# A change to a kernel

A Trainium2 kernel in raw Bass. Each change is traced through the code before it is run; then its result is given, and at the end why.

## The inputs

From the reference program:

~~~python
D_MODEL = 1024
BATCH = 1
SEQ = 512
DEPTH = 2
GRID_W = 64
CTX_LEN = 256
CONV_W = 512
CONV_K = 31
CONV_GROUPS = 8
RWKV_W = D_MODEL - CONV_W
HEAD = 64
N_HEADS = RWKV_W // HEAD
DECAY_RANK = 64
ICLR_RANK = 64
GATE_RANK = 160
SHIFT_K = 3
CONV_IN = 2 * CONV_W
RWKV_IN = 3 * RWKV_W + DECAY_RANK + ICLR_RANK + GATE_RANK
IN_COLS = CONV_IN + RWKV_IN
D_FF = -(-8 * D_MODEL // (3 * 256)) * 256
RMS_EPS = 1e-6
LN_EPS = 1e-5
GN_EPS = 64e-5
DECAY_SCALE = 0.606531
DEPTH_2 = 1
HEAD_DIM = 64
GQA_HEADS = 8
GQA_KV_HEADS = 2
GQA_GROUP = GQA_HEADS // GQA_KV_HEADS
DIFF_HEADS = 4
DIFF_V_DIM = 2 * HEAD_DIM
MIX_WIDTH = GQA_HEADS * HEAD_DIM + DIFF_HEADS * DIFF_V_DIM
A_Q_COLS = GQA_HEADS * HEAD_DIM
A_KV_COLS = GQA_KV_HEADS * HEAD_DIM
B_QK_COLS = DIFF_HEADS * 2 * HEAD_DIM
B_V_COLS = DIFF_HEADS * DIFF_V_DIM
QKV_COLS = A_Q_COLS + 2 * A_KV_COLS + 2 * B_QK_COLS + B_V_COLS
Q_BLOCK = 128
ROPE_THETA = 10000.0
N_EXPERTS = 32
TOP_K = 4
D_FF_2 = D_MODEL
SWIGLU_LIMIT = 7.0
def setup_inputs(seed=0):
    out = dict(first_inputs(seed))
    for name, value in second_inputs(seed + 1).items():
        if name != "x":
            out[name + "_2"] = value
    return out
def setup_inputs(seed=0):
    import zlib
    import numpy as np
    out = dict(_drawn_inputs(seed))
    spreads = {}
    factors = {'norm1_g': 3.325,
     'norm2_g': 4.054,
     'conv_b': 4.714,
     'cnorm_g': 6.199,
     'cnorm_b': 6.209,
     'decay_up': 3.767,
     'gn_g': 7.01,
     'gn_b': 6.611,
     'g_attn_2': 4.298,
     'gqa_q_norm_2': 8.0,
     'gqa_k_norm_2': 8.0,
     'diff_lambda_2': 2.799,
     'diff_subln_2': 3.944,
     'b_router_2': 17.981,
     'b_in_2': 8.0,
     'b_out_2': 25.687,
     'g_ffn_2': 2.785}
    for name, (base, spread) in spreads.items():
        noise = np.random.default_rng([zlib.crc32(name.encode()), seed]).standard_normal(out[name].shape)
        drawn = base * np.exp(spread * noise) if base else spread * noise
        out[name] = __import__('jax').numpy.asarray(drawn.astype(out[name].dtype))
    for name, factor in factors.items():
        out[name] = (out[name] * factor).astype(out[name].dtype)
    return out
~~~

## The kernel

This version passes the check below. Parts that the changes do not touch are left out, as marked.

~~~python
import numpy as np
from contextlib import ExitStack, contextmanager
# ... lines 3 to 9 stand in the diff
P = 128
DM = 1024
KT = DM // P
SEQ, CTX = 512, 256
GRID_W, GRID_R = 64, 8
GAP = 15
XO = CTX + GAP
W = XO + SEQ
TAPS = 31
PADW = GAP + W + GAP
FT = 22
RING = 4
SLOT = 2048
C = 64
CS, XS = CTX // C, SEQ // C
DECAY = 0.606531
LEVELS = (2, 4, 8, 16, 32)
KEYS = CTX + SEQ
TK, TQ = KEYS // P, SEQ // P
# ... lines 29 to 34 stand in the diff
LAMBDA_INIT = 0.8 - 0.6 * float(np.exp(0.0))
LAYER_VECS = [("ada_b", 48), ("norm1", 8), ("norm2", 8), ("k_k", 4), ("k_a", 4), ("r_k", 4), ("gn_g", 4),
              ("gn_b", 4), ("conv_b", 4), ("cn_g", 4), ("cn_b", 4), ("conv_w", 4 * TAPS), ("shift_w", 48)]
# ... lines 38 to 56 left out
class Counts:
    def __init__(self):
        self.seen, self.turn, self.per = {}, None, {}
    def value(self, sem, n):
        return n if self.turn is None else self.turn * self.per[sem] + n
    def next(self, sem, more=1):
        self.seen[sem] = self.seen.get(sem, 0) + more
        return self.value(sem, self.seen[sem])
    def skip(self, sem, more=1):
        self.seen[sem] = self.seen.get(sem, 0) + more
    @contextmanager
    def loop(self, eng, loops, per):
        start = dict(self.seen)
        self.per = per
        if len(loops) == 1:
            with eng.Fori(0, loops[0]) as e:
                self.turn = e
                yield e, e
                self.turn = None
        else:
            with eng.Fori(0, loops[0]) as r:
                with eng.Fori(0, loops[1]) as e:
                    self.turn = r * loops[1] + e
                    yield self.turn, e
                    self.turn = None
        turns = int(np.prod(loops))
        for sem in set(self.seen) | set(per):
            n = self.seen.get(sem, 0) - start.get(sem, 0)
            assert n == per.get(sem, 0), (sem, n, per.get(sem, 0))
            self.seen[sem] = start.get(sem, 0) + n * turns
class Results:
# ... lines 88 to 90 left out
    def pair(self, owner):
        self.n[owner] += 1
        self.tile += 1
        return (self.tile - 1) % 4
    def place(self, owner):
        j = self.pair(owner)
        stands = self.last.get(j, (None, 0))
        self.last[j] = (owner, self.n[owner])
        return (j,) + stands
# ... lines 100 to 113 left out
    for i, (name, owner) in enumerate(names):
# ... lines 115 to 118 left out
class Chunk:
# ... lines 120 to 124 left out
    def owner(self, name, g):
# ... lines 126 to 129 left out
    def count(self, name, g):
        _, o, n = self.plan[name, g]
        return self.number(o, n)
def recurrence_turns(w, eng, banks, per, emit_ctx):
    base = banks.n
    for turns, first, last in ((CS, (0, CTX - C), (XO, XO + SEQ - C)), (XS, (XO, XO + SEQ - C), None)):
# ... lines 136 to 149 left out
    for name, b, owner in names:
# ... lines 151 to 153 left out
EPLAN, EPLAN_N = expert_plan()
class Turn:
# ... lines 156 to 158 left out
    def count(self, name, before=False):
        _, o, n = EPLAN[name]
        return self.i * EPLAN_N[o] + (self.base[o] + n - (EPLAN_N[o] if before else 0))
    def stands(self, name):
# ... lines 163 to 168 left out
        return [(o, self.count(user, before)) for o, (_, user, before) in need.items()]
def build(nc, ins, out):
    ctx = ExitStack()
# ... lines 172 to 190 stand in the diff
        zoff = 20 * W
        zp = work[:, zoff:zoff + 4 * PADW].rearrange("p (k w) -> p k w", k=4)
        scr = work[:, zoff + 4 * PADW:zoff + 4 * PADW + 4 * W].rearrange("p (k w) -> p k w", k=4)
        toff = zoff + 4 * PADW + 4 * W
        tmp = work[:, toff:toff + 2 * (W + 2)].rearrange("p (k w) -> p k w", k=2)
# ... lines 196 to 201 stand in the diff
        at = [0]
        def carve(n):
            at[0] += n
            assert at[0] <= work.shape[1], at[0]
            return work[:, at[0] - n:at[0]]
        con2 = carve(NC2)
        q_buf = carve(8 * SEQ).rearrange("p (k c) -> p k c", k=8)
        k_buf = carve(6 * KEYS).rearrange("p (k c) -> p k c", k=6)
        v_buf = carve(TK * 640).rearrange("p (t c) -> p t c", t=TK)
        pt_buf = carve(2 * TK * SEQ).rearrange("p (b t q) -> p b t q", b=2, t=TK)
        sq_buf = work[:, at[0] - 2 * TK * SEQ:at[0] - 2 * TK * SEQ + 6 * KEYS].rearrange("p (k c) -> p k c", k=6)
        prob = carve(4 * KEYS).rearrange("p (b c) -> p b c", b=4)
        neg_max, row_sum, row_inv = carve(64), carve(64), carve(64)
        lam = sb("lam", 8)
        rope_tmp = carve(SEQ)
        at[0] = NC2
        htok = carve(TQ * DM).rearrange("p (t c) -> p t c", t=TQ)
        y_acc = carve(KT * SEQ).rearrange("p (k c) -> p k c", k=KT)
# ... lines 220 to 228 stand in the diff
        gates = carve(TQ * EC).rearrange("p (t c) -> p t c", t=TQ)
        picked = carve(TQ * NE).rearrange("p (t c) -> p t c", t=TQ)
        logit = carve(TQ * NE).rearrange("p (t c) -> p t c", t=TQ)
        top8 = carve(TQ * 8).rearrange("p (t c) -> p t c", t=TQ)
        idx8 = carve(TQ * 8).rearrange("p (t c) -> p t c", t=TQ)
        idxf = carve(TQ * 8).rearrange("p (t c) -> p t c", t=TQ)
        expv = carve(TQ * 4).rearrange("p (t c) -> p t c", t=TQ)
# ... lines 236 to 238 left out
        psum = ctx.enter_context(nc.psum_tensor("psum", [P, 8 * 512], F32))[:, :].rearrange("p (b c) -> p b c", b=8)
# ... lines 240 to 245 left out
        def C2(name):
            o, c = C2OFF[name]
            return con2[:, o:o + c]
# ... lines 249 to 253 left out
        slot_loaded = [sem(f"slot_loaded{i}") for i in range(RING)]
        slot_used = sem("slot_used")
        ready = {o: sem(f"product_ready_{o}") for o in ("dve", "act")}
        freed = {o: sem(f"product_read_{o}") for o in ("dve", "act")}
        dve_chain = sem("dve_chain")
# ... lines 259 to 265 left out
        h_ready = sem("h_ready")
# ... lines 267 to 300 left out
        sel_ready = sem("sel_ready")
        gate_ready = sem("gate_ready")
        glu_ready = sem("glu_ready")
        sig_ready = sem("sig_ready")
# ... lines 305 to 310 stand in the diff
        fin_log = sem("fin_log")
        fin_std = sem("fin_std")
# ... lines 313 to 321 left out
        def parts(with_ctx):
            return ((xs, 0), (cs, 1)) if with_ctx else ((xs, 0),)
# ... lines 324 to 327 left out
        def halves(j):
            return psum[:, 2 * j, :], psum[:, 2 * j + 1, 0:CTX]
# ... lines 330 to 362 left out
        def _(sp):
# ... lines 364 to 378 left out
            def expert_weights(e, turn, late):
                for j in range(EXPERT_SLOTS):
                    sp.wait_ge(slot_used, turn * EXPERT_SLOTS + (MIX_SLOTS + j + 1 - RING + late))
                    if j < KT:
                        src = ins["w_in"][bass.ds(e, 1), P * j:P * j + P, :].rearrange("o p c -> (o p) c")
                        dst = ring[:, j % RING, :]
                    else:
                        f = 2 * P * (j - KT)
                        src = ins["w_out"][bass.ds(e, 1), f:f + 2 * P, :].rearrange("o (f p) c -> (o p) f c", p=P)
                        dst = ring[:, j % RING, :].rearrange("p (f c) -> p f c", f=2)
# ... lines 389 to 408 left out
        def _(pe):
# ... lines 410 to 413 left out
            def matmul(*args, **kwargs):
                mm = pe.matmul(*args, **kwargs)
                if used_up[0]:
                    mm.then_inc(slot_used, used_up[0])
                    used_up[0] = 0
                return mm
            def take_slot():
                n = slot[0]
                slot[0] += 1
                pe.wait_ge(slot_loaded[n % RING], 16 * (n // RING + 1))
                return ring[:, n % RING, :]
            def product(owner, terms, with_ctx=True, rows=P, used=0, with_x=True):
                j, stands, n_stands = banks.place(owner)
                if stands:
                    pe.wait_ge(freed[stands], n_stands)
                px, pc = halves(j)
                n = len(terms)
                for i, (lhs, rhs) in enumerate(terms):
                    if with_x:
                        mm = matmul(px[0:rows], lhs, xs(rhs), start=(i == 0), stop=(i == n - 1))
                if with_ctx:
                    for i, (lhs, rhs) in enumerate(terms):
                        mm = matmul(pc[0:rows], lhs, cs(rhs), start=(i == 0), stop=(i == n - 1))
                mm.then_inc(ready[owner], 1)
                used_up[0] += used
# ... lines 439 to 594 left out
            def mix_out(gup, with_ctx):
# ... lines 596 to 599 left out
                for t in range(4):
                    j, stands, n_stands = banks.place("dve")
                    if stands:
                        pe.wait_ge(freed[stands], n_stands)
                    for f, b in parts(with_ctx):
                        dst = halves(j)[b]
# ... lines 606 to 609 left out
            def output_projection(with_ctx):
                pe.wait_ge(freed["dve"], banks.n["dve"])
                pe.wait_ge(conv_done, w.next(conv_done, 4))
                for t in range(4):
                    wt = take_slot().rearrange("p (k c) -> p k c", k=KT)
                    for h in range(2):
                        product("dve", [(wt[:, k, 128 * h:128 * h + 128], ht[:, k, :]) for k in range(KT)], with_ctx, used=h)
            def output_projection_2():
                pe.wait_ge(attended, w.next(attended))
                pe.wait_ge(freed["act"], banks.n["act"])
                for t in range(4):
# ... lines 621 to 633 stand in the diff
                    for h in range(2):
                        j, stands, n_stands = banks.place("dve")
                        if stands:
                            pe.wait_ge(freed[stands], n_stands)
                        px, pc = halves(j)
                        dsts = ((px, CTX, 768), (pc, 0, CTX))[:2 if with_ctx else 1]
                        for dst, a, b in dsts:
                            for k in range(FT):
                                mm = matmul(dst, parts[k // 8][:, k % 8, 128 * h:128 * h + 128], act_ff[:, k, a:b],
                                               start=(k == 0), stop=(k == FT - 1))
                                if h and dst is dsts[-1][0] and k in (7, 15):
                                    mm.then_inc(slot_used, 1)
                        mm.then_inc(ready["dve"], 1)
                        used_up[0] += h
# ... lines 648 to 668 left out
            def qkv():
                pe.wait_ge(h_ready, w.next(h_ready, KT))
                for cols, used in ((256, 1), (256, 1), (128, 1)):
                    wt = take_slot().rearrange("p (k c) -> p k c", k=KT)
                    for t in range(TK):
                        j, stands, n_stands = banks.place("act")
                        if stands:
                            pe.wait_ge(freed[stands], n_stands)
# ... lines 677 to 681 left out
                for t in range(7):
                    wt = take_slot().rearrange("p (k c) -> p k c", k=KT)
# ... lines 684 to 686 left out
                for t in range(6):
                    pe.wait_ge(head_sq, w.next(head_sq))
                    j, stands, n_stands = banks.place("act")
# ... lines 690 to 695 left out
                for t in range(14):
                    if t < 6:
                        pe.wait_ge(qk_normed, w.next(qk_normed))
                    j, stands, n_stands = banks.place("dve")
                    if stands:
                        pe.wait_ge(freed[stands], n_stands)
                    src = k_buf[:, t, CTX:KEYS] if t < 2 else q_buf[:, t - 2, :] if t < 10 else k_buf[:, t - 8, CTX:KEYS]
                    matmul(psum[:, 2 * j, :], C2("rot"), src, start=True, stop=True).then_inc(ready["dve"], 1)
            def attention():
                pe.wait_ge(roped, w.next(roped, 14))
                pending = []
                def turn_over(n):
                    pe.wait_ge(prob_ready, w.next(prob_ready))
                    j, stands, n_stands = banks.place("act")
# ... lines 710 to 715 left out
                def weigh(head):
                    pe.wait_ge(freed["act"], banks.n["act"])
                    j, stands, n_stands = banks.place("act")
# ... lines 719 to 726 left out
                for n, (head, qt, maps) in enumerate(GROUPS):
                    for kind, tile, key, r in maps:
                        j, stands, n_stands = banks.place("act")
# ... lines 730 to 741 left out
                for t in range(4):
                    pe.wait_ge(head_sq, w.next(head_sq))
                    j, stands, n_stands = banks.place("act")
# ... lines 745 to 747 left out
            def routing():
                pe.wait_ge(h_ready, w.next(h_ready, KT))
                misc = take_slot()
                for t in range(TQ):
                    j, stands, n_stands = banks.place("dve")
                    if stands:
                        pe.wait_ge(freed[stands], n_stands)
# ... lines 755 to 758 left out
                for t in range(TQ):
                    j, stands, n_stands = banks.place("act")
                    if stands:
                        pe.wait_ge(freed[stands], n_stands)
# ... lines 763 to 766 left out
                for t in range(TQ + 1):
                    j, stands, n_stands = banks.place("dve")
                    if stands:
                        pe.wait_ge(freed[stands], n_stands)
# ... lines 771 to 774 left out
                j, stands, n_stands = banks.place("dve")
                if stands:
                    pe.wait_ge(freed[stands], n_stands)
# ... lines 778 to 781 left out
                for k in range(KT):
                    j, stands, n_stands = banks.place("dve")
                    if stands:
                        pe.wait_ge(freed[stands], n_stands)
                    mm = matmul(psum[:, 2 * j, :], misc[0:NE, 256 + P * k:256 + P * k + P], gate_t[0:NE, :], start=True, stop=True)
                    mm.then_inc(ready["dve"], 1)
                used_up[0] += 1
# ... lines 789 to 791 left out
            def gather():
                for k in range(KT):
                    for t in range(TQ):
# ... lines 795 to 806 stand in the diff
                    def slot_of_turn():
                        n = n_slot[0]
                        n_slot[0] += 1
                        pe.wait_ge(slot_loaded[n % RING], i * (16 * EXPERT_SLOTS // RING) + (loads[n % RING] + 16 * (n // RING + 1)))
                        return ring[:, n % RING, :]
                    pe.wait_ge(freed["act"], turn.count("gather", True))
                    for o, n in turn.stands("hidden"):
                        pe.wait_ge(freed[o], n)
                    for k in range(KT):
                        wt = slot_of_turn()
# ... lines 817 to 819 left out
                        if k < KT - 1:
                            used_up[0] += 1
                    mm.then_inc(ready["dve"], 1)
                    used_up[0] += 1
                    pe.wait_ge(sel_ready, w.next(sel_ready))
                    for o, n in turn.stands("gather"):
# ... lines 826 to 836 stand in the diff
                    for t in range(TQ):
                        mm = pe.transpose(psum[:, 4, P * t:P * t + P], sel_gate[:, t, :], ident)
                    mm.then_inc(ready["dve"], 1)
                    pe.wait_ge(act_ready, w.next(act_ready))
                    for o, n in turn.stands("expert_out"):
                        pe.wait_ge(freed[o], n)
                    for h in range(4):
                        wt = slot_of_turn().rearrange("p (f c) -> p f c", f=2)
# ... lines 845 to 850 left out
                    assert used_up[0] == 1
                for o in ("dve", "act"):
                    banks.n[o] += int(np.prod(loops)) * EPLAN_N[o]
            def first_gather():
                pe.wait_ge(sel_ready, w.next(sel_ready))
                gather()
                banks.n["act"] += 1
# ... lines 858 to 868 stand in the diff
                banks.last = {}
            mean_square(True)
# ... lines 871 to 883 left out
            with pe.If_eq(over, 1):
                pe.wait_ge(cleared, w.next(cleared))
# ... lines 886 to 897 left out
        def _(dve):
            w = Counts()
            banks = Results()
            tt, ts, stt = dve.tensor_tensor, dve.tensor_scalar, dve.scalar_tensor_tensor
# ... lines 902 to 948 left out
            def token_shift(layer):
                for n in range(16):
# ... lines 951 to 953 left out
                    dst = (rkv[:, n, :] if n < 12 else lo[:, n - 12, :])[0:rows]
# ... lines 955 to 1010 left out
            def recurrence(layer):
# ... lines 1012 to 1049 left out
                for t, col, next_col, emit in recurrence_turns(w, dve, banks, per, layer == 0):
# ... lines 1051 to 1088 left out
                    for g in range(2 if emit else 0):
# ... lines 1090 to 1092 left out
                        dve.wait_ge(freed["dve"], t.count("y", g))
# ... lines 1094 to 1098 left out
                    dve.wait_ge(freed["dve"], t.count("s", 1))
# ... lines 1100 to 1122 left out
            def add_gated(gate, layer, with_ctx, permuted):
                for k in range(KT):
# ... lines 1125 to 1132 left out
                    if with_ctx:
                        c = cs(xt[:, k, :])
                        ins = stt(c, pc, mod[layer % 2][:, gate, k, 1:2], c, ALU.mult, ALU.add)
# ... lines 1136 to 1156 stand in the diff
            dve.wait_ge(consts_in, 32)
            dve.memset(xt[:, :, CTX:XO], 0.0).then_inc(dve_chain, 1)
            dve.wait_ge(dve_chain, w.next(dve_chain))
            dve.memset(rs, 1.0).then_inc(dve_chain, 1)
# ... lines 1161 to 1164 left out
            for layer in range(2):
                updated()
                if layer == 0:
# ... lines 1168 to 1173 stand in the diff
                modulation(layer + 1)
                group_norm(0, layer == 0)
                key_norm(layer)
                dve.memset(ht[:, 4:8, :], 0.0)
# ... lines 1178 to 1180 left out
                group_norm(4, layer == 0)
                mix_out(layer)
# ... lines 1183 to 1189 stand in the diff
            def lambdas():
                v = C2("lam").rearrange("p (a b c) -> p a b c", a=2, b=2)
# ... lines 1192 to 1194 left out
                dve.tensor_reduce(lam[:, 0:2], prod, AX_X, ALU.add).then_inc(lam_ready, 1)
                dve.wait_ge(lam_ready, w.next(lam_ready))
                dve.wait_ge(lam_exp, w.next(lam_exp))
                stt(lam[:, 4:5], lam[:, 3:4], -LAMBDA_INIT, lam[:, 2:3], ALU.add, ALU.subtract).then_inc(dve_chain, 1)
                dve.wait_ge(dve_chain, w.next(dve_chain))
                ts(lam[:, 5:6], V("subln"), 1.0 - LAMBDA_INIT, None, ALU.mult).then_inc(dve_chain, 1)
                dve.wait_ge(dve_chain, w.next(dve_chain))
            def norm_and_rope():
# ... lines 1203 to 1206 left out
                for t in range(6):
                    dve.wait_ge(gstd, w.next(gstd))
                    dst, a = (k_buf[:, t, :], 0) if t < 2 else (q_buf[:, t - 2, :], CTX)
                    stt(dst, dst, V("k_norm" if t < 2 else "q_norm"), sq_buf[:, t, a:KEYS], ALU.mult, ALU.mult).then_inc(qk_normed, 1)
                dve.wait_ge(qk_normed, w.next(qk_normed, 6))
                for t in range(14):
                    j = banks.pair("dve")
                    dve.wait_ge(ready["dve"], banks.n["dve"])
                    dst = k_buf[:, t, CTX:KEYS] if t < 2 else q_buf[:, t - 2, :] if t < 10 else k_buf[:, t - 8, CTX:KEYS]
                    tt(rope_tmp, psum[:, 2 * j, :], C2("sin"), ALU.mult).then_inc(freed["dve"], 1)
                    tt(dst, dst, C2("cos"), ALU.mult).then_inc(dve_chain, 1)
                    dve.wait_ge(dve_chain, w.next(dve_chain))
                    tt(dst, dst, rope_tmp, ALU.add).then_inc(roped, 1)
                    dve.wait_ge(roped, w.next(roped))
            def attention():
                numbers, n_map = [], 0
                def finish(n):
                    nums, first = numbers[n]
# ... lines 1225 to 1227 left out
                    dve.reciprocal(row_inv[:, first:first + m], row_sum[:, first:first + m]).then_inc(dve_chain, 1)
                    dve.wait_ge(dve_chain, w.next(dve_chain))
                    if m == 1:
                        ts(a, a, row_inv[:, first:first + 1], None, ALU.mult).then_inc(prob_ready, 1)
# ... lines 1232 to 1234 left out
                    tt(row_inv[:, first + 1:first + 2], row_inv[:, first + 1:first + 2], lam[:, 4:5], ALU.mult).then_inc(dve_chain, 1)
# ... lines 1236 to 1268 left out
            def routing():
# ... lines 1270 to 1295 left out
                for t in range(TQ):
                    g = gates[:, t, 0:NE]
                    for j in range(TOPK):
                        ts(hot, iota[:, 0:NE], idxf[:, t, j:j + 1], None, ALU.is_equal).then_inc(dve_chain, 1)
# ... lines 1300 to 1304 left out
                    ts(g, g, einv[:, t:t + 1], None, ALU.mult).then_inc(dve_chain, 1)
# ... lines 1306 to 1315 left out
                ts(rank[:, :, 0:NE], rank[:, :, 0:NE], 1.0, None, ALU.subtract).then_inc(dve_chain, 1)
# ... lines 1317 to 1323 left out
                dve.tensor_reduce(esum[:, 0:1], psum[:, 2 * j, 0:NE], AX_X, ALU.max).then_inc(freed["dve"], 1)
                dve.wait_ge(freed["dve"], banks.n["dve"])
                ts(flag[:, 0:1].bitcast(mybir.dt.int32), esum[:, 0:1], float(CAP), None, ALU.is_gt).then_inc(rank_ready, 1)
# ... lines 1327 to 1336 left out
            def select(dst, col, gated, sem):
                for t in range(TQ):
                    ins = ts(dst[:, t, :], C2("iota"), rank[:, t, bass.ds(col, 1)], gates[:, t, bass.ds(col, 1)] if gated else None,
# ... lines 1340 to 1351 stand in the diff
                    bias = C2("b_in")
                    for dst, b, c in ((glu, 0, 0), (lin, 2, KT)):
                        bc = bias[:, bass.ds(e * 16 + c, KT)].rearrange("p (k c) -> p k c", c=1).to_broadcast([P, KT, P])
                        ins = tt(dst.rearrange("p (k c) -> p k c", k=KT), psum[:, b:b + 2, :].rearrange("p b (k c) -> p (b k) c", c=P), bc, ALU.add)
                    ins.then_inc(freed["dve"], 1)
                    dve.wait_ge(freed["dve"], turn.count("hidden"))
                    ts(glu, glu, LIMIT, None, ALU.min).then_inc(glu_ready, 1)
                    dve.wait_ge(glu_ready, w.next(glu_ready))
                    ts(lin, lin, LIMIT, -LIMIT, ALU.min, ALU.max).then_inc(dve_chain, 1)
# ... lines 1361 to 1363 left out
                    dve.wait_ge(sig_ready, w.next(sig_ready))
                    tt(sig, sig, lin, ALU.mult).then_inc(act_ready, 1)
                    dve.wait_ge(act_ready, w.next(act_ready))
                    for k in range(KT):
# ... lines 1368 to 1378 stand in the diff
                    tt(y_acc[:, k, :], y_acc[:, k, :], psum[:, k % 4, :], ALU.add).then_inc(freed["dve"], 1)
                    if k == KT - 1:
# ... lines 1381 to 1389 left out
            attention()
            add_gated(2, 2, False, False)
# ... lines 1392 to 1398 stand in the diff
            select(sel, 0, False, sel_ready)
            banks.n["act"] += 1
            dve.wait_ge(freed["act"], banks.n["act"])
            experts([NE], 0)
            last_add()
# ... lines 1404 to 1410 stand in the diff
            for k in range(KT):
                x = xs(xt[:, k, :])
# ... lines 1413 to 1415 left out
            tt(xs(ht), xs(xt), xs(xt), ALU.mult).then_inc(fin_sq, 1)
            dve.wait_ge(fin_std, 1)
            for k in range(KT):
                stt(xs(xt[:, k, :]), xs(xt[:, k, :]), V("final2", k), xs(rs), ALU.mult, ALU.mult).then_inc(fin_x, 1)
# ... lines 1420 to 1423 left out
        def _(act):
# ... lines 1425 to 1439 left out
            def norm(shift, layer, with_ctx, final=False):
# ... lines 1441 to 1452 left out
                for k in range(0 if final else KT):
# ... lines 1454 to 1456 left out
                    ins.then_inc(h_ready, 1)
# ... lines 1458 to 1468 left out
            def raw_columns(layer):
                for n in range(16):
# ... lines 1471 to 1476 left out
                    dst = tmp[0:rows, n % 2, 1:1 + W]
# ... lines 1478 to 1564 left out
            def feed_forward(with_ctx):
                for t in range(FT // 2):
                    for h in range(2):
                        n = 2 * t + h
                        j = banks.pair("act")
                        act.wait_ge(ready["act"], banks.n["act"])
                        px, pc = halves(j)
                        if n >= 4:
                            act.wait_ge(freed["dve"], banks.n["dve"] + h - 3)
                        s = silu_ff[:, n % 4, :]
                        ins = fn(s[:, CTX:768], px, ACT.Silu)
                        if with_ctx:
                            ins = fn(s[:, 0:CTX], pc, ACT.Silu)
                        ins.then_inc(freed["act"], 1)
                    for _ in range(2):
                        banks.pair("dve")
# ... lines 1581 to 1656 left out
            def attention():
                n_map = [0]
                def turn_over(n):
                    head, qt, _ = GROUPS[n]
                    j = banks.pair("act")
                    act.wait_ge(ready["act"], banks.n["act"])
                    src = psum[:, 2 * j:2 * j + 2, :].rearrange("p b c -> p (b c)")[:, 0:KEYS].rearrange("p (t q) -> p t q", q=P)
                    fn(pt_buf[:, head % 2, :, P * qt:P * qt + P], src, ACT.Copy).then_inc(freed["act"], 1)
                def weigh(head):
# ... lines 1666 to 1670 left out
                    else:
# ... lines 1672 to 1674 left out
                        fn(junk, junk, ACT.Copy).then_inc(head_sq, 1)
                        act.wait_ge(head_sq, w.next(head_sq))
                for n, (head, qt, maps) in enumerate(GROUPS):
                    for _ in maps:
# ... lines 1679 to 1683 left out
                        src = psum[:, 2 * j:2 * j + 2, :].rearrange("p b c -> p (b c)")[:, 0:KEYS]
                        fn(prob[:, m % 4, :], src, ACT.Exp, bias=neg_max[:, m:m + 1], scale=0.125, accum_out=row_sum[:, m:m + 1]).then_inc(freed["act"], 1)
# ... lines 1686 to 1691 left out
                for t in range(4):
                    j = banks.pair("act")
                    act.wait_ge(ready["act"], banks.n["act"])
                    fn(q_buf[:, t, :], psum[:, 2 * j, :], ACT.Ln, bias=EPS, scale=float(DM // P)).then_inc(freed["act"], 1)
                act.wait_ge(freed["act"], banks.n["act"])
                for t in range(4):
                    fn(q_buf[:, t, :], q_buf[:, t, :], ACT.Exp, scale=-0.5).then_inc(gstd, 1)
            def routing():
                for t in range(TQ):
                    banks.pair("dve")
                for t in range(TQ):
                    j = banks.pair("act")
                    act.wait_ge(ready["act"], banks.n["act"])
                    fn(htok[:, t, :], psum[:, 2 * j:2 * j + 2, :].rearrange("p b c -> p (b c)"), ACT.Copy).then_inc(freed["act"], 1)
# ... lines 1706 to 1709 left out
            def copy_selected(own=False):
                fn(x_sel, psum[:, 4:6, :].rearrange("p b (k c) -> p (b k) c", c=P), ACT.Copy).then_inc(freed["act"], 1)
            def experts(loops):
                base = dict(banks.n)
                with w.loop(act, loops, {glu_ready: 1}) as (i, _):
                    turn = Turn(base, i)
                    act.wait_ge(glu_ready, w.next(glu_ready))
# ... lines 1717 to 1724 stand in the diff
            act.wait_ge(lam_ready, w.next(lam_ready))
            fn(lam[:, 2:4], lam[:, 0:2], ACT.Exp).then_inc(lam_exp, 1)
# ... lines 1727 to 1730 left out
            for _ in range(8):
# ... lines 1732 to 1747 left out
            fn(xs(rs), psum[:, 0, :], ACT.Ln, bias=EPS).then_inc(fin_log, 1)
            act.wait_ge(fin_log, 1)
            fn(xs(rs), xs(rs), ACT.Exp, scale=-0.5).then_inc(fin_std, 1)
# ... lines 1751 to 1785 left out
        for n, src in (("k_k", "k_k"), ("k_a", "k_a"), ("r_k", "r_k"), ("gn_g", "gn_g"), ("gn_b", "gn_b"),
                       ("conv_b", "conv_b"), ("cn_g", "cnorm_g"), ("cn_b", "cnorm_b")):
# ... lines 1788 to 1859 left out
    first = (i % 32) < 16
# ... lines 1861 to 1886 left out
    ins = {n: nc.dram_tensor(n, a.shape, F32, kind="ExternalInput").ap() for n, a in arrays.items()}
# ... lines 1888 to 1891 left out
~~~

## The check

Each version is built for the chip and then run in the instruction-level simulator with its race detector on. The run must end, and the outputs must be finite and agree with the reference within bounds. A version can fail by a data race, a semaphore race, a deadlock, NaN or inf, wrong values, a read of memory that it has not written, or a refusal by the build. The simulator fills memory that was never written with NaN and refuses most reads of bytes that still belong to an earlier tile.

## Change 1, to the kernel above

~~~diff
--- before.py
+++ after.py
@@ -3,7 +3,7 @@
 import concourse.bass as bass
 from concourse import mybir
 F32 = mybir.dt.float32
-U32 = mybir.dt.uint32
+U32, I32, F32R = mybir.dt.uint32, mybir.dt.int32, mybir.dt.float32r
 ALU = mybir.AluOpType
 ACT = mybir.ActivationFunctionType
 AX_X = mybir.AxisListType.X
@@ -29,6 +29,7 @@
 NE, TOPK, CAP = 32, 4, P
 ROUNDS = SEQ // CAP
 EXPERT_SLOTS = 12
+FF_SLOT = (66, 142)
 MIX_SLOTS = 192
 ALPHA, LIMIT = 1.702, 7.0
 EPS, LN_EPS, GN_EPS = 1e-6, 1e-5, 64e-5
@@ -172,19 +173,23 @@
     with ctx:
         def sb(name, cols, parts=P):
             return ctx.enter_context(nc.sbuf_tensor(name, [parts, cols], F32))[:, :]
+        def sb_split(name, cols):
+            with nc.sbuf_tensor(name + "_parts", [P, cols], F32R) as t:
+                as_parts = t[:, :]
+            return sb(name, cols), as_parts
         def sem(name):
             return ctx.enter_context(nc.semaphore(name))
         xt = sb("xt", KT * W).rearrange("p (k w) -> p k w", k=KT)
-        ht = sb("ht", KT * W).rearrange("p (k w) -> p k w", k=KT)
-        ring = sb("ring", RING * SLOT).rearrange("p (s c) -> p s c", s=RING)
+        ht, ht_low = (t.rearrange("p (k w) -> p k w", k=KT) for t in sb_split("ht", KT * W))
+        ring, ring_low = (t.rearrange("p (s c) -> p s c", s=RING) for t in sb_split("ring", RING * SLOT))
         vec = sb("vec", NV)
         con = sb("con", NC)
         mod = [sb(f"mod{b}", 96).rearrange("p (q k c) -> p q k c", q=6, k=KT) for b in range(2)]
         gain = [sb(f"gain{b}", 32).rearrange("p (h k c) -> p h k c", h=2, k=KT) for b in range(2)]
-        rs = sb("rs", W)
+        rs, rs_parts = sb_split("rs", W)
         mark, junk = sb("mark", 1), sb("junk", 1)
-        ahead = sb("ahead", 4 * 512)
-        work = sb("work", 12 * W + 4 * W + 4 * W + 4 * PADW + 4 * W + 4450)
+        ahead, ahead_parts = sb_split("ahead", 4 * 512)
+        work, work_parts = sb_split("work", 12 * W + 4 * W + 4 * W + 4 * PADW + 4 * W + 4450)
         rkv = work[:, 0:12 * W].rearrange("p (k w) -> p k w", k=12)
         lo = work[:, 12 * W:16 * W].rearrange("p (k w) -> p k w", k=4)
         kk = work[:, 16 * W:20 * W].rearrange("p (k w) -> p k w", k=4)
@@ -196,6 +201,9 @@
         row = work[0:2, toff + 1600:toff + 1600 + 2048].rearrange("p (b c) -> p b c", b=2)
         act_ff = work[:, 0:FT * (SEQ + CTX)].rearrange("p (k w) -> p k w", k=FT)
         silu_ff = work[:, FT * 768:FT * 768 + 4 * 768].rearrange("p (k w) -> p k w", k=4)
+        ht_high = work_parts[:, (FT + 4) * 768:(FT + 4) * 768 + KT * W].rearrange("p (k w) -> p k w", k=KT)
+        y_high, y_low, spread = ahead_parts[:, 0:DM], ahead_parts[:, DM:2 * DM], rs_parts[:, 0:SEQ]
+        w_high = ahead_parts.rearrange("p (h k c) -> p h k c", h=2, k=KT)
         rec = work[:, zoff:zoff + 21 * 512 + 64]
         def wide(i, n=1):
             return rec[:, 512 * i:512 * (i + n)]
@@ -220,9 +228,9 @@
         x_sel = carve(DM).rearrange("p (k c) -> p k c", k=KT)
         glu, lin, sig = carve(DM), carve(DM), carve(DM)
         y_sel = carve(DM)
+        place_gate = carve(2)
         sel = carve(SEQ).rearrange("p (t c) -> p t c", t=TQ)
         sel_gate = carve(SEQ).rearrange("p (t c) -> p t c", t=TQ)
-        spread = carve(SEQ)
         gate_t = carve(SEQ)
         EC = ROUNDS * NE + 1
         rank = carve(TQ * EC).rearrange("p (t c) -> p t c", t=TQ)
@@ -305,6 +313,9 @@
         act_ready = sem("act_ready")
         cleared = sem("cleared")
         logs = sem("logs")
+        weights_split = sem("weights_split")
+        input_split = sem("input_split")
+        y_split = sem("y_split")
         fin_chain = sem("fin_chain")
         fin_sq = sem("fin_sq")
         fin_ms = sem("fin_ms")
@@ -621,13 +632,29 @@
                     wt = take_slot().rearrange("p (k c) -> p k c", k=KT)
                     for h in range(2):
                         product("dve", [(wt[:, k, 128 * h:128 * h + 128], ht[:, k, :]) for k in range(KT)], False, used=h)
+            def split_product(owner, h, w_low, with_ctx, first):
+                j, stands, n_stands = banks.place(owner)
+                if stands:
+                    pe.wait_ge(freed[stands], n_stands)
+                pe.wait_ge(weights_split, w.next(weights_split))
+                for f, b in parts(with_ctx):
+                    dst = halves(j)[b]
+                    for k in range(KT):
+                        if first and b == 0:
+                            pe.wait_ge(input_split, w.next(input_split))
+                        for n, (lhs, rhs) in enumerate(((w_high[:, h, k, :], ht_high[:, k, :]), (w_high[:, h, k, :], ht_low[:, k, :]),
+                                                        (w_low[:, k, :], ht_high[:, k, :]))):
+                            mm = matmul(dst, lhs, f(rhs), start=(k == 0 and n == 0), stop=(k == KT - 1 and n == 2))
+                mm.then_inc(ready[owner], 1)
+                used_up[0] += h
             def feed_forward(with_ctx):
-                pe.wait_ge(h_ready, w.next(h_ready, KT))
+                w.skip(h_ready, KT)
                 for t in range(FT // 2):
                     for owner in ("act", "dve"):
-                        wt = take_slot().rearrange("p (k c) -> p k c", k=KT)
+                        take_slot()
+                        wt = ring_low[:, (slot[0] - 1) % RING, :].rearrange("p (k c) -> p k c", k=KT)
                         for h in range(2):
-                            product(owner, [(wt[:, k, 128 * h:128 * h + 128], ht[:, k, :]) for k in range(KT)], with_ctx, used=h)
+                            split_product(owner, h, wt[:, :, 128 * h:128 * h + 128], with_ctx, t == 0 and owner == "act" and h == 0)
                 pe.wait_ge(freed["dve"], banks.n["dve"])
                 for t in range(4):
                     parts = [take_slot().rearrange("p (k c) -> p k c", k=KT) for _ in range(3)]
@@ -795,12 +822,14 @@
                         mm = matmul(psum[:, 4 + k // 4, P * (k % 4):P * (k % 4) + P], htok[:, t, P * k:P * k + P], sel[:, t, :],
                                     start=(t == 0), stop=(t == TQ - 1))
                 mm.then_inc(ready["act"], 1)
-            def add_back(turn, k):
-                pe.matmul(psum[:, k % 4, :], y_sel[:, P * k:P * k + P], spread, start=True, stop=True).then_inc(ready["dve"], 1)
+            def add_back(k):
+                for n, y in enumerate((y_high, y_low)):
+                    mm = pe.matmul(psum[:, k % 4, :], y[:, P * k:P * k + P], spread, start=(n == 0), stop=(n == 1))
+                mm.then_inc(ready["dve"], 1)
             def experts(loops, slots_before):
                 base = dict(banks.n)
                 loads = [16 * ((slots_before + s) // RING) for s in range(RING)]
-                with w.loop(pe, loops, {sel_ready: 1, gate_ready: 1, act_ready: 1}) as (i, _):
+                with w.loop(pe, loops, {sel_ready: 1, gate_ready: 1, act_ready: 1, y_split: 1}) as (i, _):
                     turn = Turn(base, i)
                     used_up[0] = 1
                     n_slot = [0]
@@ -826,11 +855,11 @@
                         pe.wait_ge(freed[o], n)
                     gather()
                     pe.wait_ge(freed["dve"], turn.count("spread", True))
-                    pe.wait_ge(freed["act"], turn.count("expert_out", True))
+                    pe.wait_ge(y_split, w.next(y_split))
                     for k in range(KT):
                         for o, n in turn.stands(f"add{k}"):
                             pe.wait_ge(freed[o], n)
-                        add_back(turn, k)
+                        add_back(k)
                     pe.wait_ge(gate_ready, w.next(gate_ready))
                     for o, n in turn.stands("spread"):
                         pe.wait_ge(freed[o], n)
@@ -858,11 +887,11 @@
                 pe.wait_ge(freed["act"], banks.n["act"])
             def last_add():
                 pe.wait_ge(freed["dve"], banks.n["dve"])
-                pe.wait_ge(freed["act"], banks.n["act"])
+                pe.wait_ge(y_split, w.next(y_split))
                 for k in range(KT):
                     if k >= 4:
                         pe.wait_ge(freed["dve"], banks.n["dve"] - 3)
-                    add_back(None, k)
+                    add_back(k)
                     banks.n["dve"] += 1
                 for o in ("dve", "act"):
                     pe.wait_ge(freed[o], banks.n[o])
@@ -1136,21 +1165,47 @@
                     ins.then_inc(freed["dve"], 1)
                     if k == KT - 1:
                         dve.wait_ge(freed["dve"], banks.n["dve"])
-            def feed_forward(with_ctx):
-                for t in range(FT // 2):
-                    for _ in range(2):
-                        banks.pair("act")
-                    for h in range(2):
-                        n = 2 * t + h
-                        j = banks.pair("dve")
+            def feed_forward(layer):
+                with_ctx = layer == 0
+                slot0 = FF_SLOT[layer]
+                n0 = dict(banks.n)
+                products = [("act", "act", "dve", "dve")[i % 4] for i in range(2 * FT)]
+                def split_weights(i):
+                    slot, h = slot0 + i // 2, i % 2
+                    dve.wait_ge(slot_loaded[slot % RING], 16 * (slot // RING + 1))
+                    if i >= 2:
+                        owner = products[i - 2]
+                        dve.wait_ge(ready[owner], n0[owner] + products[:i - 1].count(owner))
+                    src, low = (t[:, slot % RING, :].rearrange("p (k c) -> p k c", k=KT)[:, :, 128 * h:128 * h + 128] for t in (ring, ring_low))
+                    dve.tensor_copy(w_high[:, h], src).then_inc(dve_chain, 1)
+                    dve.wait_ge(dve_chain, w.next(dve_chain))
+                    tt(low, src, w_high[:, h].bitcast(F32), ALU.subtract).then_inc(weights_split, 1)
+                    w.skip(weights_split)
+                split_weights(0)
+                split_weights(1)
+                for k in range(KT):
+                    dve.wait_ge(h_ready, w.next(h_ready))
+                    for f, b in parts(with_ctx):
+                        ins = dve.tensor_copy(f(ht_high[:, k, :]), f(ht[:, k, :]))
+                    ins.then_inc(dve_chain, 1)
+                    dve.wait_ge(dve_chain, w.next(dve_chain))
+                    for f, b in parts(with_ctx):
+                        ins = tt(f(ht_low[:, k, :]), f(ht[:, k, :]), f(ht_high[:, k, :]).bitcast(F32), ALU.subtract)
+                    ins.then_inc(input_split, 1)
+                for i, owner in enumerate(products):
+                    j = banks.pair(owner)
+                    if owner == "dve":
+                        n = i // 4 * 2 + i % 2
                         dve.wait_ge(ready["dve"], banks.n["dve"])
                         px, pc = halves(j)
-                        dve.wait_ge(freed["act"], banks.n["act"] - 1 + h)
+                        dve.wait_ge(freed["act"], banks.n["act"] - 1 + i % 2)
                         s = silu_ff[:, n % 4, :]
                         ins = tt(act_ff[:, n, CTX:768], px, s[:, CTX:768], ALU.mult)
                         if with_ctx:
                             ins = tt(act_ff[:, n, 0:CTX], pc, s[:, 0:CTX], ALU.mult)
                         ins.then_inc(freed["dve"], 1)
+                    if i + 2 < len(products):
+                        split_weights(i + 2)
             def updated():
                 dve.memset(mark, 0.0).then_inc(x_updated, 1)
                 dve.wait_ge(x_updated, w.next(x_updated))
@@ -1168,6 +1223,7 @@
                     modulation(0)
                 clear_pads()
                 norm(0, layer, True)
+                w.skip(h_ready, KT)
                 gated_values(layer)
                 token_shift(layer)
                 long_convolution(layer)
@@ -1183,7 +1239,7 @@
                 add_gated(2, layer, layer == 0, True)
                 updated()
                 norm(1, layer, layer == 0)
-                feed_forward(layer == 0)
+                feed_forward(layer)
                 add_gated(5, layer, layer == 0, False)
             updated()
             norm(0, 1, False, "final1")
@@ -1340,12 +1396,19 @@
                              ALU.is_equal, *([ALU.mult] if gated else []))
                 ins.then_inc(sem, 1)
                 dve.wait_ge(sem, w.next(sem))
+            def split_output():
+                dve.tensor_copy(y_high, y_sel).then_inc(dve_chain, 1)
+                dve.wait_ge(dve_chain, w.next(dve_chain))
+                tt(y_low, y_sel, y_high.bitcast(F32), ALU.subtract).then_inc(y_split, 1)
+                dve.wait_ge(y_split, w.next(y_split))
             def experts(loops, first):
                 base = dict(banks.n)
-                with w.loop(dve, loops, {sel_ready: 1, gate_ready: 1, act_ready: 1, glu_ready: 1, sig_ready: 1, dve_chain: 2}) as (i, e):
+                with w.loop(dve, loops, {y_split: 1, sel_ready: 1, gate_ready: 1, act_ready: 1, glu_ready: 1, sig_ready: 1, dve_chain: 3}) as (i, e):
                     turn = Turn(base, i)
                     dve.wait_ge(freed["act"], turn.count("gather", True))
                     dve.wait_ge(freed["dve"], turn.count("spread", True))
+                    dve.wait_ge(freed["act"], turn.count("expert_out", True))
+                    split_output()
                     select(sel_gate, i + first, True, gate_ready)
                     select(sel, i + (first + 1), False, sel_ready)
                     dve.wait_ge(ready["dve"], turn.count("hidden"))
@@ -1368,11 +1431,14 @@
                         dve.wait_ge(ready["dve"], turn.count(f"add{k}"))
                         tt(y_acc[:, k, :], y_acc[:, k, :], psum[:, k % 4, :], ALU.add).then_inc(freed["dve"], 1)
                     dve.wait_ge(ready["dve"], turn.count("spread"))
-                    dve.tensor_copy(spread, psum[:, 4, :]).then_inc(freed["dve"], 1)
+                    dve.tensor_reduce(place_gate[:, 0:1], psum[:, 4, :], AX_X, ALU.max)
+                    ts(spread, psum[:, 4, :], 0.0, None, ALU.is_gt).then_inc(freed["dve"], 1)
                     dve.wait_ge(freed["dve"], turn.count("spread"))
                 for o in ("dve", "act"):
                     banks.n[o] += int(np.prod(loops)) * EPLAN_N[o]
             def last_add():
+                dve.wait_ge(freed["act"], banks.n["act"])
+                split_output()
                 for k in range(KT):
                     banks.n["dve"] += 1
                     dve.wait_ge(ready["dve"], banks.n["dve"])
@@ -1392,7 +1458,7 @@
             updated()
             norm(1, 2, False)
             routing()
-            dve.memset(spread, 0.0).then_inc(dve_chain, 1)
+            ts(spread, C2("cos"), 0.0, None, ALU.mult).then_inc(dve_chain, 1)
             dve.wait_ge(dve_chain, w.next(dve_chain))
             dve.memset(y_sel, 0.0).then_inc(dve_chain, 1)
             dve.wait_ge(dve_chain, w.next(dve_chain))
@@ -1404,7 +1470,7 @@
             over = dve.alloc_register("over_dve")
             dve.reg_load(over, flag[0:1, 0:1].bitcast(mybir.dt.int32))
             with dve.If_eq(over, 1):
-                dve.memset(spread, 0.0).then_inc(cleared, 1)
+                ts(spread, C2("cos"), 0.0, None, ALU.mult).then_inc(cleared, 1)
                 dve.wait_ge(cleared, w.next(cleared))
                 experts([ROUNDS - 1, NE], NE)
                 last_add()
@@ -1717,8 +1783,9 @@
                     fn(sig, glu, ACT.Sigmoid, scale=ALPHA).then_inc(sig_ready, 1)
                     act.wait_ge(ready["act"], turn.count("gather"))
                     copy_selected()
+                    act.wait_ge(freed["dve"], turn.count("spread"))
                     act.wait_ge(ready["act"], turn.count("expert_out"))
-                    fn(y_sel, psum[:, 6:8, :].rearrange("p b c -> p (b c)"), ACT.Copy).then_inc(freed["act"], 1)
+                    fn(y_sel, psum[:, 6:8, :].rearrange("p b c -> p (b c)"), ACT.Identity, scale=place_gate[:, 0:1]).then_inc(freed["act"], 1)
                 for o in ("dve", "act"):
                     banks.n[o] += int(np.prod(loops)) * EPLAN_N[o]
             act.wait_ge(x_updated, w.next(x_updated))
~~~

### Trace

1. Hunks in order.
- Imports: the names I32 and F32R.
- `FF_SLOT = (66, 142)`: first ring slot of each layer's feed-forward.
- `sb_split`: float32r views of ht, ring, rs, ahead and work.
- `ht_high` in work; `w_high`, `y_high`, `y_low` in ahead; `spread` in rs.
- `place_gate = carve(2)` replaces 512 carved columns.
- Semaphores weights_split, input_split, y_split.
- PE: `split_product`, two-matmul `add_back`, y_split waits in the expert loop and `last_add`.
- DVE: `feed_forward` splits weights and input; `w.skip(h_ready, KT)`; `split_output`; dve_chain 3 per turn; reduce plus `is_gt` for spread; two memsets become `ts`.
- ACT: a wait on spread, then Identity scaled by `place_gate`.

2. Views and space. The `_parts` tensor leaves its `with` before `sb(name, cols)` takes the same number of bytes, so the two share an address if release is by stack, and the peak does not grow. Does `ht_high` fit work? W = 256+15+512 = 783 and PADW = 813. Work is 24·783 + 4·813 + 4450 = 26494 columns. `ht_high` runs from 26·768 = 19968 to 19968 + 6264 = 26232. It fits, and it starts where `silu_ff` ends.

3. What else lives at 19968..26232? In the two layers, `scr`, `tmp` (from 22044), `row` and `rec` (15660..26476). `rec` already covers `tmp` in every recurrence, so the borders of `tmp` cannot be relied on from one layer to the next; `clear_pads()` runs in each layer, its body left out. All these users precede the second norm. The gap columns of `ht_high` stay unwritten, but PE reads only through `xs` and `cs`.

4. Ring numbers. A feed-forward takes 22 + 12 = 34 slots. 142 − 66 = 76 leaves 42 for layer 1's earlier part, and 66 − 42 = 24 is one more modulation: 1024·6144/(128·2048) = 24 slots, which fits layer 0's extra `modulation(0)`. The loads themselves are left out, but the pair is consistent.

5. First products. `split_weights(0)` waits slot 66: index 2, value 16·17 = 272, as PE's `take_slot` would. It copies 128 columns per k to `w_high[:, 0]`, waits dve_chain, then subtracts in place into `ring_low`. Could the low write destroy a half still needed? h = 0 and h = 1 touch disjoint columns, and each element is read and written at one position by a two-input op. PE reads the slot after `weights_split`; the reload follows `slot_used`, which rides on a later matmul, and the Trainium skill has matmuls complete in program order. The slot is therefore held long enough.

6. Is `w_high` overwritten under a matmul? `split_weights(i)` for i ≥ 2 waits for product i−2. For i = 2: owner act, `products[:1]` counts 1, so n0+1. For i = 22: product 20 is act, and `products[:21]` counts 11 act. For i = 43: product 41 is act, `products[:42]` counts 22. All are that product's own number.

7. Could this cycle? Product i needs split i, issued after DVE has handled product i−2. At i = 4, PE also needs act's bank back; ACT's silu depends only on product 0. ACT at n = 4 waits for DVE's n = 0 (product 2); DVE reads it before split 4, which feeds product 4. The act n = 4 product is product 8. Slot m needs slot m−4 released by slot m−3's first matmul, and DVE asks for it after it has split both halves of slot m−1. No cycle. DVE's `banks.n["act"] - 1 + i % 2` gives n0+1 and n0+2 for i = 2, 3, as needed.

8. Counts. h_ready per layer on DVE: skip 8, then eight single waits; ACT gives 8 per norm. PE skips 8 and takes 8 input_split waits in the first product's x part, covering its context part too. weights_split: 44 against 44. `parts = [...]` is local to PE's `feed_forward`; `split_product` sees the outer function.

9. Expert turn 0. DVE waits expert_out before. If gather is 1 and expert_out 2 in act's plan, the value is the base. `y_sel` was set to zero, so `split_output` reads written bytes. It raises y_split to 1; PE waits 1. In turn 15 PE waits 16; last_add of the first round waits 33. dve_chain gains one, matching 2 to 3.

10. Overwrites. `y_high` in turn i: PE's adds of turn i−1 were consumed by DVE through `ready["dve"]` for add7. `spread`: written after this turn's add7, and read next turn after PE's wait on spread. `y_sel`: ACT writes after spread(i), behind DVE's split(i). `place_gate`: rewritten only after DVE waited for expert_out(i−1). The reduce carries no increment, but the skill gives VectorE a strict FIFO and a pipeline flush per op; the following `ts` increments after the reduce has finished.

11. Cycle in the turn? ACT copies the gather, then waits spread; PE's spread waits for that copy; DVE reaches spread after the adds, which need y_split given at turn start. PE's expert_out needs act_ready, the bank and its slots of weights. It advances.

12. Does ACT's `turn.count("spread")` have the right base? It uses ACT's `banks.n["dve"]`, formerly not needed in this loop. Routing makes 4+5+1+8 = 18 dve products; ACT's printed routing counts four. Four lines after that loop (1706 to 1709) are left out. If the 14 are missing, the wait is weak and `place_gate` races. The printed lines do not decide it.

13. Values. One token per slot with a positive gate: row maximum is the gate, `is_gt` gives exact 0/1, scaling moves to y by partition (slot). High times high plus two cross terms keeps near fp32 accuracy. `spread` in rs is zeroed from `cos`, which sits in con2 and stays intact; the final norm rewrites `xs(rs)` later. Outputs read by float32r matmuls are all written by VectorE as float32r. ScalarE's scale may be a [128,1] operand.

14. Weighing. No printed line shows a fault. The riskiest new access is ACT's read of `place_gate`, closed by `act.wait_ge(freed["dve"], turn.count("spread"))` if its base is complete; next come the layout of ahead and `FF_SLOT`. The forecast is a pass, with a data race as the alternative.

Verdict before the run: it passes the check (chance of passing: 66 in 100).

### Result

The version passed the check.

## Why change 1 passed

A near version was refused by the build:

~~~text
AssertionError: memset: ap has dtype dt.float32r, which MEMSET cannot write (the compiler back end fails NEFF generation with NCC_IXCG864, an ISA check); memset a float32 bitcast of the access pattern instead, ap.bitcast(dt.float32), which fills it with the constant's float32 bits (a float32r matmul truncates the low 12 mantissa bits of whatever the tile holds)
  line 1951, in kernel: build(nc, ins, out)
  line 921, in build: @block.vector
  line 1456, in _: dve.memset(spread.bitcast(F32R), 0.0).then_inc(dve_chain, 1)
~~~

From that version to this one (the hunks that bear on the fault; 10 others are left out):

~~~diff
--- before.py
+++ after.py
@@ -1454,5 +1459,5 @@
             norm(1, 2, False)
             routing()
-            dve.memset(spread.bitcast(F32R), 0.0).then_inc(dve_chain, 1)
+            ts(spread, C2("cos"), 0.0, None, ALU.mult).then_inc(dve_chain, 1)
             dve.wait_ge(dve_chain, w.next(dve_chain))
             dve.memset(y_sel, 0.0).then_inc(dve_chain, 1)
@@ -1466,5 +1471,5 @@
             dve.reg_load(over, flag[0:1, 0:1].bitcast(mybir.dt.int32))
             with dve.If_eq(over, 1):
-                dve.memset(spread.bitcast(F32R), 0.0).then_inc(cleared, 1)
+                ts(spread, C2("cos"), 0.0, None, ALU.mult).then_inc(cleared, 1)
                 dve.wait_ge(cleared, w.next(cleared))
                 experts([ROUNDS - 1, NE], NE)
~~~

`spread` becomes a float32r view of `rs`, and the first turn's `add_back` multiplies by it before any turn has filled it, so the kernel sets it to zero first. The old code did that with `dve.memset(spread, 0.0)`. Kept on the new view, that instruction is refused: the near version's `dve.memset(spread.bitcast(F32R), 0.0)` stopped the build with "ap has dtype dt.float32r, which MEMSET cannot write". The rule comes from that message, which names an ISA check of the compiler back end; the skill pages do not state it.

Both places where the memset stood, before `experts([NE], 0)` and inside `If_eq(over, 1)`, now read `ts(spread, C2("cos"), 0.0, None, ALU.mult)`. A `tensor_scalar` does write float32r here, as the passing build shows for this line and for the `is_gt` line. Its source is a constant table of the same 512 columns, which `norm_and_rope` also uses, so its finite values times zero give zeros. `y_sel` is still a float32 tile, so its own `memset` stays legal.

The 10 other hunks between the two versions are not printed, and the message names none of them. The near version with only its memsets changed is not run.

On a chip. No chip run of this version is shown, and a pass in the simulator leaves that open.

The trace in hindsight. The forecast was right. Step 13 decided it: `spread` "is zeroed from `cos`", and the matmul operands are written as float32r. It never asked why the memset had to go, so the legality of the new zeroing was assumed. Step 10 overreaches with "a pipeline flush per op": the VectorE page says that flush is not a data-visibility fence, so it cannot prove that the reduce has landed. Its other orders hold. The numbers in steps 2 to 9 recount correctly, among them 26494, 26232, 272, 22, 44 and 33. Step 4's 24-slot modulation, step 9's expert plan and step 12's base rest on left-out lines; the pass settles them for the simulator only. Step 14's alternative, a data race, did not appear.

To carry over. When a buffer is retyped to float32r, check each instruction that writes it, the initial zeroing included: MEMSET cannot write float32r, while the `tensor_scalar`, `tensor_copy` and `tensor_tensor` writes in this kernel build.
